# A change to a kernel

A Trainium2 kernel in raw Bass. Each change is traced through the code before it is run; then its result is given, and at the end why.

## The inputs

From the reference program:

~~~python
D_MODEL = 2048
BATCH = 1
SEQ = 256
DEPTH = 2
HEAD_DIM = 128
MIX_WIDTH = 2048
Q_BLOCK = 128
ROPE_THETA = 10000.0
EPS = 1e-6
MASKED = -1e30
FORCED = 1e9
NSA_HEADS = 8
NSA_KV_GROUPS = 2
NSA_CMP_LEN = 32
NSA_CMP_STRIDE = 16
NSA_CMP_HIDDEN = 256
NSA_SEL_LEN = 64
NSA_SEL_TOPN = 16
NSA_WINDOW = 512
DIFF_HEADS = 4
DIFF_QK_DIM = 64
DIFF_V_DIM = 128
DSA_HEADS = 12
DSA_KV_HEADS = 4
IDX_HEADS = 16
IDX_DIM = 64
DSA_TOPK_MAX = 256
MEM_HEADS = 4
MEM_LEN = 256
EVEN_SPLITS = (
    NSA_HEADS * HEAD_DIM,
    6 * NSA_KV_GROUPS * HEAD_DIM,
    NSA_HEADS * 3,
    NSA_HEADS * HEAD_DIM,
    DIFF_HEADS * 2 * DIFF_QK_DIM,
    DIFF_HEADS * 2 * DIFF_QK_DIM,
    DIFF_HEADS * DIFF_V_DIM,
    DIFF_HEADS * DIFF_V_DIM,
    MEM_HEADS * HEAD_DIM,
    MEM_HEADS * HEAD_DIM,
)
EVEN_IN = sum(EVEN_SPLITS)
ODD_IN = sum(ODD_SPLITS)
N_MIXERS = 2
N_ATTN_LAYERS = (DEPTH + N_MIXERS - 1) // N_MIXERS
N_RNN_LAYERS = DEPTH // N_MIXERS
GRID_W = 64
N_KV_HEADS = 4
CONV_W = 4
def setup_inputs(seed=0):
    out = dict(first_inputs(seed))
    for name, value in second_inputs(seed + 1).items():
        if name != "x":
            out[name + "_2"] = value
    return out
def setup_inputs(seed=0):
    import zlib
    import numpy as np
    out = dict(_drawn_inputs(seed))
    spreads = {}
    factors = {'mem_norm_gain': 8.0,
     'mem_qk_gain': 8.0,
     'nsa_qk_gain': 8.0,
     'diff_qk_gain': 4.472,
     'diff_lambda': 5.586,
     'diff_subln_gain': 4.977,
     'dsa_qk_gain': 8.0,
     'norm_mix_2': 3.554,
     'norm_ffn_2': 2.804,
     'attn_q_gain_2': 8.0,
     'attn_k_gain_2': 8.0,
     'rnn_b_a_2': 49.386,
     'rnn_b_i_2': 36.29,
     'rnn_conv_b_2': 3.407}
    for name, (base, spread) in spreads.items():
        noise = np.random.default_rng([zlib.crc32(name.encode()), seed]).standard_normal(out[name].shape)
        drawn = base * np.exp(spread * noise) if base else spread * noise
        out[name] = __import__('jax').numpy.asarray(drawn.astype(out[name].dtype))
    for name, factor in factors.items():
        out[name] = (out[name] * factor).astype(out[name].dtype)
    return out
~~~

## The kernel

This version passes the check below. Parts that the changes do not touch are left out, as marked.

~~~python
import math
from contextlib import ExitStack
import numpy as np
import concourse.bass as bass
import concourse.mybir as mybir
F32 = mybir.dt.float32
F32R = mybir.dt.float32r
BF16 = mybir.dt.bfloat16
ACT = mybir.ActivationFunctionType
ALU = mybir.AluOpType
AX = mybir.AxisListType.X
P = 128
T = 256
# ... lines 14 to 18 left out
DH = 128
NSA_H, NSA_G = 8, 2
NSA_R = NSA_H // NSA_G
DIFF_H, DIFF_D = 4, 64
# ... lines 23 to 26 left out
GQA_H, GQA_G = 16, 4
CMP_LEN, CMP_STRIDE, CMP_HID = 32, 16, 256
NCMP = (T - CMP_LEN) // CMP_STRIDE + 1
D_FF = 5632
FT = D_FF // P
CHUNK = 512
RAW = 4
# ... lines 34 to 38 left out
EVEN = dict(q=0, kc=1024, vc=1280, ks=1536, vs=1792, kw=2048, vw=2304, g=2560, z=2584,
            bq=3608, bk=4120, bv=4632, bz=5144, mq=5656, mz=6168)
# ... lines 41 to 54 left out
LAMBDA_INIT = 0.8 - 0.6 * math.exp(-0.3 * 0)
# ... lines 56 to 79 left out
    for half, tag in ((64, "128"), (32, "64")):
        put("cos" + tag, np.cos(angles(tok, half)))
        put("sin" + tag, np.sin(angles(tok, half)))
    last = np.zeros((64,), np.int64)
# ... lines 84 to 94 left out
class Signal:
    def __init__(self, ctx, nc, name, step=1):
        self.sem = ctx.enter_context(nc.semaphore(name))
        self.base = 0
        self.step = step
    def at(self, n):
        return (self.base + n) * self.step
    def advance(self, n):
        self.base += n
    def mark(self):
        return Mark(self.sem, self.base, self.step)
class Mark:
    def __init__(self, sem, base, step):
        self.sem, self.base, self.step = sem, base, step
    def at(self, n):
        return (self.base + n) * self.step
class Chain:
    def __init__(self, ctx, nc, name):
        self.sem = ctx.enter_context(nc.semaphore(name))
# ... lines 114 to 120 left out
def build(nc, i, out):
    ctx = ExitStack()
    with ctx:
# ... lines 124 to 128 left out
        def take(name, shape, dt=F32, offset=None):
# ... lines 130 to 157 left out
        e.CB, _ = take("causal_bf16", [P, P], BF16)
        e.IB, _ = take("ident_bf16", [P, P], BF16)
        e.NB, nb_off = take("topk_bias_bf16", [P, MT, T], BF16)
        e.LAM, _ = take("lambda", [P, 8])
# ... lines 162 to 184 left out
        e.turned = lambda q: e.PR[:, q % 2, (2048, 3608)[q // 2]:(2048, 3608)[q // 2] + 4 * T]
        e.PS = ctx.enter_context(nc.psum_tensor("psum", [P, 8, 512], F32))
# ... lines 187 to 198 left out
        e.s_hroot = Signal(ctx, nc, "s_hroot")
        e.s_hnorm = Signal(ctx, nc, "s_hnorm")
        e.s_roped = Signal(ctx, nc, "s_roped")
        e.s_turned = Signal(ctx, nc, "s_turned")
        e.s_quarterturned = Signal(ctx, nc, "s_quarterturned")
# ... lines 204 to 209 stand in the diff
        e.s_inverse = Signal(ctx, nc, "s_inverse")
        e.s_factor = Signal(ctx, nc, "s_factor")
        e.s_pturned = Signal(ctx, nc, "s_pturned")
        e.s_pcopied = Signal(ctx, nc, "s_pcopied")
        e.s_pv = Signal(ctx, nc, "s_pv")
# ... lines 215 to 226 left out
        e.s_first = Signal(ctx, nc, "s_first")
# ... lines 228 to 291 left out
        e.v_chain, e.a_chain, e.p_chain = (Chain(ctx, nc, f"s_{n}_chain") for n in ("vector", "scalar", "pool"))
# ... lines 293 to 297 left out
        flow.add(Gemm, evac="kv", prep=Summed(e, GC_MEM, [e.s_early] + [e.s_memt[b // 2] for b in range(1, 8)], STREAM), beside=Constants(e))
        even = Even(e)
        flow.add(Gemm, evac="proj", prep=Given(e, e.X[:], GC_NORM, e.s_x, [e.s_xt[b // 2] for b in range(8)], GIVEN_LEAD), post=even.heads, beside=even)
        flow.add(Gemm, evac="resid", prep=LateGated(e, even, [(EVEN["q"], EVEN["z"], 1024), (EVEN["bq"], EVEN["bz"], 512),
                                                              (EVEN["mq"], EVEN["mz"], 512)], MIXED_LEAD))
        odd = Odd(e)
        flow.add(Gemm, evac="proj", prep=Norm(e, e.X[:], GC_NORM + KT, lead=CHUNK_LEAD, quarters=(0, 1, 2)), post=odd.heads, beside=odd)
        flow.add(Gemm, evac="resid", prep=LateGated(e, odd, [(ODD["q"], ODD["z"], 1536), (ODD["mq"], ODD["mz"], 512)]))
        gqa = Gqa(e)
        flow.add(Gemm, evac="proj", prep=Norm(e, e.X[:], GC_MIX, lead=CHUNK_LEAD, quarters=(0, 1, 2)), post=gqa.heads, beside=gqa)
        proj = flow.stages[-1]
        flow.add(Gemm, evac="resid", prep=GqaTurn(e, gqa, proj), beside=GqaLate(gqa, proj.granules), order=LATE_QUARTER)
        flow.add(FfnUp, prep=Norm(e, e.X[:], GC_FFN, lead=CHUNK_LEAD, quarters=(0, 1, 2)))
        flow.add(FfnDown)
        rnn = Recurrent(e)
        flow.add(Gemm, evac="xy", prep=Norm(e, e.X[:], GC_MIX + KT, lead=HALF_LEAD), beside=rnn)
        flow.add(Gemm, evac="resid", prep=RnnTurn(e, rnn))
        flow.add(FfnUp, prep=Norm(e, e.X[:], GC_FFN + KT, lead=CHUNK_LEAD, quarters=(0, 1, 2)))
# ... lines 316 to 322 left out
        return dict(first=CHUNK, view=lambda c, q: v[:, q, :, bass.ds(c * CHUNK, CHUNK)])
    def chunked(w, chunks):
        v = w.rearrange("(q k p) n -> p q k n", p=P, k=4)
        return dict(first=chunks[0][1], chunks=chunks, view=lambda c, q: v[:, q, :, chunks[c][0]:chunks[c][0] + chunks[c][1]])
# ... lines 327 to 344 left out
def load(e, sp, g, dst, src, k=None):
    slot = k
# ... lines 347 to 349 left out
    sp.dma_start(dst, src).then_inc(e.s_load[slot].sem, 16)
# ... lines 351 to 357 left out
def arrived(e, eng, slot, rounds):
    eng.wait_ge(e.s_load[slot].sem, e.s_load[slot].at(rounds))
# ... lines 360 to 400 left out
class Stage:
# ... lines 402 to 413 left out
    def split_hi(self, act, j, slot, rounds, n=GRAN):
        e = self.e
        if not self.opening(j):
            act.wait_ge(self.load[slot].sem, self.load[slot].at(rounds))
        for b in range(2):
            if self.opening(j):
                self.prep.turn_hi(act, 0, (b,))
                if b == 0:
                    act.wait_ge(e.s_opening.sem, e.s_opening.at(1))
                    e.nc.scalar.activation(e.WH[0][:, 0:n // 4], e.RAW[0][:, 0:n // 4], ACT.Copy).then_inc(e.s_openhi.sem, 1)
                    act.wait_ge(e.s_opening_next.sem, e.s_opening_next.at(1))
                    e.nc.scalar.activation(e.WH[0][:, n // 4:n // 2], e.RAW[0][:, n // 4:n // 2], ACT.Copy).then_inc(self.hi.sem, 1)
# ... lines 426 to 430 left out
            e.nc.scalar.activation(e.WH[(2 * slot + b) % HL][:, 0:n // 2], e.RAW[slot][:, b * n // 2:(b + 1) * n // 2],
                                   ACT.Copy).then_inc(self.hi.sem, 1)
    def split_lo(self, dve, j, slot, n=GRAN, between=None):
# ... lines 434 to 458 left out
class Gemm(Stage):
    def __init__(self, e, prev, evac, prep=None, post=None, beside=None, order=()):
# ... lines 461 to 467 left out
        self.kind, self.post, self.last = evac, post, n - 1
# ... lines 469 to 474 left out
        self.evac = e.s_evac.mark()
# ... lines 476 to 483 left out
        at = 2 * ((self.first_bank + c) % 2)
# ... lines 485 to 489 left out
    def sync(self, sp):
        e = self.e
        for j, (c, q) in enumerate(self.order):
# ... lines 493 to 497 left out
            if self.opening(j):
                dst = e.RAW[0][:].rearrange("p (k n) -> p k n", n=w)
                for k, part in enumerate((e.s_opening, e.s_opening_next)):
                    sp.dma_start(dst[:, k:k + 1], self.view(c, q)[:, k:k + 1]).then_inc(part.sem, 16)
                self.prev.second(sp)
                sp.dma_start(dst[:, 2:4], self.view(c, q)[:, 2:4]).then_inc(e.s_load[0].sem, 16)
            elif not self.fetched(j):
                load(e, sp, self.g0 + j, e.RAW[j % 4][:, 0:4 * w].rearrange("p (k n) -> p k n", n=w), self.view(c, q), j % 4)
    def evacuate(self, eng, c):
# ... lines 507 to 509 left out
        if self.kind in ("proj", "xy", "kv"):
            if self.kind == "kv":
                dst = e.KV[:, c // 2][:, :, c % 2 * CHUNK:c % 2 * CHUNK + w]
            elif self.kind == "xy":
                dst = self.beside.tokens(c)
            else:
                dst = e.PR[:, :, x0:x0 + w]
# ... lines 517 to 584 left out
        for part in (self.prep, self.beside, self.post):
# ... lines 586 to 625 left out
class First(Stage):
# ... lines 627 to 631 left out
    def before_load(self, sp, j):
        e, i = self.e, self.e.i
        if j == 0:
            sp.dma_start(e.turned(0)[:, 0:2 * T], i["mem_turned"][:, 0:2 * T]).then_inc(e.s_early.sem, 16)
        if 0 < j < 4:
            sp.dma_start(e.turned(j), i["mem_turned"][:, 4 * j * T:4 * (j + 1) * T]).then_inc(e.s_memt[j].sem, 16)
        if j == 6:
            sp.dma_start(e.CT[:, P:CT_N], i["consts"][:, P:CT_N]).then_inc(e.s_const.sem, 16)
        if 8 <= j < 12:
# ... lines 641 to 645 left out
            sp.dma_start(e.turned(q), i["x_turned"][:, 4 * q * T:4 * (q + 1) * T]).then_inc(e.s_xt[q].sem, 16)
# ... lines 647 to 650 left out
    def second(self, sp):
        e = self.e
        sp.dma_start(e.turned(0)[:, 2 * T:4 * T], e.i["mem_turned"][:, 2 * T:4 * T]).then_inc(e.s_memt[0].sem, 16)
# ... lines 654 to 668 left out
class Constants:
# ... lines 670 to 685 left out
    def pool(self, pool):
# ... lines 687 to 691 left out
        for at, src in self.row_loads:
            pool.dma_start(e.G[:, at:at + src.shape[1]], src.to_broadcast([P, src.shape[1]])).then_inc(e.s_rows.sem, 16)
# ... lines 694 to 697 left out
    def scalar(self, act, s):
# ... lines 699 to 701 left out
        if s == self.LAMBDA:
            act.wait_ge(e.s_setup.sem, e.s_setup.at(1))
            nc.scalar.activation(e.LAM[:, 2:4], e.LAM[:, 0:2], ACT.Exp).then_inc(e.s_setup.sem, 1)
    def vector(self, dve, s):
        e, nc, ch = self.e, self.e.nc, self.e.v_chain
        if s == self.COPY:
# ... lines 708 to 711 left out
            ch(dve, nc.vector.tensor_copy(e.CB[:], e.CT[:, CT["causal"]:CT["causal"] + P]))
            ch(dve, nc.vector.tensor_copy(e.IB[:], e.CT[:, 0:P]))
            for at, n, f in ((GROW["mem"], DH, DH ** -0.5), (GROW["mem"] + 2 * DH, DH, DH ** -0.5),
                             (GROW["nsa"], DH, DH ** -0.5), (GROW["diff"], DIFF_D, DIFF_D ** -0.5),
                             (GROW["dsa"], DH, DH ** -0.5), (GROW["aq"], DH, DH ** -0.5),
                             (GROW["subln"], DH, 1.0 - LAMBDA_INIT)):
                ch(dve, nc.vector.tensor_scalar(e.G[:, at:at + n], e.G[:, at:at + n], float(f), None, ALU.mult))
            lam = e.G[:, GROW["lam"]:GROW["lam"] + 256].rearrange("p (a b d) -> p a b d", a=2, b=2)
            ch(dve, nc.vector.tensor_tensor(e.STAT[:, 0:128].rearrange("p (a d) -> p a d", a=2), lam[:, :, 0, :], lam[:, :, 1, :], ALU.mult))
            nc.vector.tensor_reduce(e.LAM[:, 0:2], e.STAT[:, 0:128].rearrange("p (a d) -> p a d", a=2), AX, ALU.add).then_inc(e.s_setup.sem, 1)
# ... lines 722 to 729 stand in the diff
        self.out, self.evac = e.s_out.mark(), prev.evac
        e.s_out.advance(4)
    def sync(self, sp):
        e = self.e
        dst = e.out[0].rearrange("(m p) d -> p m d", p=P)
        for part, (m, lo, hi) in enumerate(((slice(0, MT), 0, 2), (slice(0, 1), 2, 4), (slice(1, 2), 2, 3), (slice(1, 2), 3, 4))):
            cols = slice(lo * CHUNK, hi * CHUNK)
            sp.wait_ge(self.evac.sem, self.evac.at(part + 1))
            sp.dma_start(dst[:, m, cols], e.X[:, m, cols]).then_inc(self.out.sem, 16)
# ... lines 739 to 747 left out
        self.banks, self.mid_tensor, self.before = banks, mid_tensor, before
# ... lines 749 to 758 left out
class Turn:
# ... lines 760 to 763 left out
        self.turned, self.ahi, self.alo = e.s_turned.mark(), e.s_ahi.mark(), e.s_alo.mark()
# ... lines 765 to 770 left out
    def turn(self, pe, q):
        e = self.e
        for k in range(4 * q, 4 * q + 4):
            self.ready(pe, k)
            b = k // 2
            before = [x for x in range(b) if self.banks[x] == self.banks[b]]
            if k % 2 == 0 and before and before[-1] // 2 not in self.quarters:
                pe.wait_ge(self.alo.sem, self.alo.at(before[-1] + 1))
# ... lines 779 to 781 left out
            if k % 2:
                last.then_inc(self.turned.sem, 1)
# ... lines 784 to 790 left out
        if self.lead is not None and q in self.lead.mid_tensor:
            self.turn(pe, self.lead.mid_tensor[q])
    def after_tensor(self, pe, q):
        if self.lead is not None and q in self.lead.late_tensor:
# ... lines 795 to 802 left out
        if self.lead is not None and q in self.lead.late_halves:
# ... lines 804 to 811 left out
        if self.lead is not None and q in self.lead.late_halves:
# ... lines 813 to 827 left out
    def source(self, eng, b):
        eng.wait_ge(self.turned.sem, self.turned.at(b + 1 - 2 * len(self.quarters)))
# ... lines 830 to 859 left out
class Norm(Turn):
# ... lines 861 to 868 left out
    def source(self, eng, b):
        q = b // 2
        if q in self.quarters:
            eng.wait_ge(self.qturned.sem, self.qturned.at(self.quarters.index(q) + 1))
# ... lines 873 to 877 left out
    def blocks(self, dve, j):
        e = self.e
        for q, first, count in self.quarters and BLOCK_SLOTS[self.slots].get(j, ()):
            if first == 0:
                dve.wait_ge(*self.final[q])
            for n in range(first, first + count):
                rows, cols = divmod(n, 4)
                src = self.src[32 * rows:32 * rows + 32, :, q * CHUNK:(q + 1) * CHUNK].rearrange("p m (k x c) -> p m k x c", k=4, x=4)[:, :, :, cols, :]
                dst = e.XB[32 * cols:32 * cols + 32, 4 * q:4 * q + 4, :].rearrange("p k (m x t) -> p m k x t", m=MT, x=4)[:, :, :, rows, :]
# ... lines 887 to 909 left out
    def after_lo(self, dve, q):
        super().after_lo(dve, q)
        e = self.e
        if q == 3:
# ... lines 914 to 916 left out
            e.nc.vector.reciprocal(e.RS[:], self.rt).then_inc(self.scaled.sem, 1)
# ... lines 918 to 933 left out
class Summed(Given):
# ... lines 935 to 956 left out
    def sum_lo(self, dve, j):
# ... lines 958 to 962 left out
        if j == self.MEAN:
# ... lines 964 to 966 left out
            e.nc.vector.reciprocal(e.RS[:], self.rt).then_inc(self.scaled.sem, 1)
# ... lines 968 to 978 left out
        tiles = [val + t * P for val, gate, w in parts for t in range(w // P)]
# ... lines 980 to 984 left out
        self.evac, self.chunks = prev.evac, prev.chunks
# ... lines 986 to 998 left out
def heads(view, at, n, w=DH):
    return view[:, :, at:at + n * w].rearrange("p m (h d) -> p m h d", h=n)
class Heads:
# ... lines 1002 to 1004 left out
        self.evac, self.square, self.hsquare, self.hmean, self.hroot, self.hnorm = (
            s.mark() for s in (e.s_evac, e.s_square, e.s_hsquare, e.s_hmean, e.s_hroot, e.s_hnorm))
        self.chunks = [[] for _ in chunks]
        of = lambda x: [c for c, (x0, w) in enumerate(chunks) if x0 <= x < x0 + w][0]
        for col, count, w, gain, rot in groups:
# ... lines 1010 to 1038 left out
        out, at = [], c0
# ... lines 1040 to 1053 left out
        at = 64 + (job["index"] % 5 * 3 + kind) * 16
        return self.e.STAT[:, at:at + n]
    def scalar(self, act, c, q):
        e = self.e
        jobs = self.of(c)
        if q == 1 and jobs:
            act.wait_ge(self.evac.sem, self.evac.at(c + 1))
            if jobs[0]["index"]:
                act.wait_ge(self.hmean.sem, self.hmean.at(jobs[0]["index"]))
# ... lines 1063 to 1068 left out
        if q == 2:
            for job in jobs:
                act.wait_ge(self.hmean.sem, self.hmean.at(job["index"] + 1))
                e.nc.scalar.activation(self.stat(job, 1), self.stat(job, 0), ACT.Sqrt).then_inc(self.hroot.sem, 1)
    def vector(self, dve, c, q):
        e = self.e
        ch = e.v_chain
        for job in self.of(c):
            h, w = job["v"].shape[2:]
            if q == 1:
                dve.wait_ge(self.hsquare.sem, self.hsquare.at(job["index"] + 1))
# ... lines 1080 to 1082 left out
            if q == 2:
                dve.wait_ge(self.hroot.sem, self.hroot.at(job["index"] + 1))
# ... lines 1085 to 1094 left out
    def pool(self, pool):
        e = self.e
        ch = e.p_chain
        mult = lambda out, a, b: e.nc.gpsimd.tensor_tensor(out, a, b, ALU.mult)
        for n, job in enumerate(self.jobs):
# ... lines 1100 to 1105 left out
            else:
                pool.wait_ge(self.hnorm.sem, self.hnorm.at(job["index"] + 1))
# ... lines 1108 to 1124 left out
            elif job["rot"] is not None:
                if job["gain"] is not None:
                    ch(pool, last)
                cos, sin, pairs = job["rot"]
                half = w // (2 * pairs)
# ... lines 1130 to 1171 left out
def tab(e, name, pairs, a, half, h):
    t = e.CT[:, CT[name]:CT[name] + MT * pairs * half].rearrange("p (m a d) -> p m a d", m=MT, a=pairs)[:, :, a, :]
    return t.unsqueeze(2).to_broadcast([P, MT, h, half])
class Pairs:
    TURN, VALUES, STATS = 1, 2, 304
    def __init__(self, e, turns, pairs, E, PT):
        self.e, self.turns, self.pairs, self.E, self.PT = e, turns, pairs, E, PT
        self.at = {p["slot"]: n for n, p in enumerate(pairs)}
        self.order = sorted(turns)
        self.hturned, self.hcopied, self.score, self.negmax, self.exp, self.clamped, self.inverse, self.factor, self.pturned, self.pcopied, \
# ... lines 1182 to 1192 stand in the diff
    def final(self, slot):
        return self.stored.sem, self.stored.at(1 + max(n for s, n in self.at.items() if s <= slot))
    def turned(self, x):
        k = max(k for k, s in enumerate(self.order) if x in self.turns[s]["cols"])
        return self.hcopied.sem, self.hcopied.at(k + 1)
# ... lines 1198 to 1203 stand in the diff
        return self.e.PS[:, 5, :].rearrange("p (i k) -> p i k", i=2)[:, :, 0:self.pairs[n]["keys"]]
    def O(self, n):
        return self.e.PS[:, 6, 0:T].rearrange("p (i d) -> p i d", i=2)
# ... lines 1207 to 1217 stand in the diff
    def sync(self, sp, s):
        pass
    def pool(self, pool):
        pass
    def tensor(self, pe, s):
        e, nc = self.e, self.e.nc
        if s in self.turns:
            t, k = self.turns[s], self.order.index(s)
# ... lines 1226 to 1233 left out
            last.then_inc(self.hturned.sem, 1)
        if s in self.at:
            n = self.at[s]
            p = self.pairs[n]
            for ready in p["scores"]:
                pe.wait_ge(*ready)
            if n:
                pe.wait_ge(self.exp.sem, self.exp.at(2 * n))
            for i in range(2):
                last = nc.tensor.matmul(self.S(n)[:, i, :].rearrange("p (m k) -> p m k", k=P), p["q"][i], p["k"][i], start=True, stop=True)
                if p["mask"] is not None:
                    bias, k0 = p["mask"]
                    last = nc.tensor.matmul(self.S(n)[:, i, k0:k0 + bias.shape[-1]], e.IB[:], bias, start=False, stop=True, skip_group_check=True)
            last.then_inc(self.score.sem, 1)
        if self.VALUES and s - self.VALUES in self.at:
            n = self.at[s - self.VALUES]
            p = self.pairs[n]
            pe.wait_ge(self.pcopied.sem, self.pcopied.at(n + 1))
            if n:
# ... lines 1253 to 1259 stand in the diff
            last.then_inc(self.pv.sem, 1)
        if s - self.TURN in self.at:
            n = self.at[s - self.TURN]
# ... lines 1263 to 1269 stand in the diff
            last.then_inc(self.pturned.sem, 1)
    def scalar(self, act, s):
        e, nc = self.e, self.e.nc
        if s - 2 in self.at:
            n = self.at[s - 2]
            act.wait_ge(self.negmax.sem, self.negmax.at(n + 1))
            if n:
                act.wait_ge(self.pturned.sem, self.pturned.at(n))
            for i in range(2):
                nc.scalar.activation(self.E[:, i, 0:self.pairs[n]["keys"]], self.S(n)[:, i, :], ACT.Exp, bias=self.col(0, n)[:, i:i + 1],
                                     accum_out=self.col(1, n)[:, i:i + 1]).then_inc(self.exp.sem, 1)
        if s - 2 - self.TURN in self.at:
            n = self.at[s - 2 - self.TURN]
            act.wait_ge(self.pturned.sem, self.pturned.at(n + 1))
            self.copy(act, n)
        if s - 2 in self.turns:
            t, k = self.turns[s - 2], self.order.index(s - 2)
# ... lines 1287 to 1290 left out
    def between(self, dve, s):
        nc = self.e.nc
        if s - 2 in self.at:
            n = self.at[s - 2]
            if self.VALUES and n >= 4:
                dve.wait_ge(self.stored.sem, self.stored.at(n - 3))
            self.maxima(dve, n)
        if self.VALUES and s - 2 - self.VALUES in self.at:
            n = self.at[s - 2 - self.VALUES]
            p = self.pairs[n]
            dve.wait_ge(self.pv.sem, self.pv.at(n + 1))
            if n in self.factors:
                dve.wait_ge(self.factor.sem, self.factor.at(self.factors.index(n) + 1))
                r = self.col(4, n)
# ... lines 1305 to 1314 stand in the diff
                ins = nc.vector.scalar_tensor_tensor(p["dst"], self.O(n)[:, 1, :], r[:, 1:2], p["dst"], ALU.mult, ALU.add)
            else:
                ins = nc.vector.tensor_tensor(p["dst"], self.O(n), r.unsqueeze(2).to_broadcast([P, 2, DH]), ALU.mult)
# ... lines 1318 to 1332 stand in the diff
    QUADS, GROUPS = 4, CMP_LEN // 4
    FOLD, SECOND = (14, 22), (15, 23)
    STATS_AT = 368
    def __init__(self, e):
        c, pr, kv = EVEN, e.PR, e.KV[:, 0]
        self.e, self.heads = e, even_heads(e)
        evac = e.s_evac.mark()
        self.evac = evac
        head = lambda x, m: pr[:, m, x:x + DH]
        keys = lambda view, x: view[:, :, x:x + DH]
        turn = lambda view, x, ready, cols=None: dict(view=view[:, :, x:x + 2 * P], heads=2, ready=ready, cols=range(x, x + 2 * P) if cols is None else cols)
# ... lines 1344 to 1351 left out
        turns = {8: turn(kv, 0, [ready(None)], ()), 9: turn(kv, 256, [ready(None)], (None,)),
                 12: turn(pr, 0, [ready(0)]), 13: turn(pr, 256, [ready(0)]), 16: turn(pr, 512, [ready(512)]), 17: turn(pr, 768, [ready(512)]),
                 20: turn(pr, c["ks"], [ready(c["ks"])]), 23: turn(pr, c["kw"], [ready(c["kw"])]),
                 32: turn(pr, c["bq"], [ready(c["bq"])]), 33: turn(pr, c["bq"] + 256, [ready(c["bq"])]),
                 36: turn(pr, c["bk"], [ready(c["bk"])]), 37: turn(pr, c["bk"] + 256, [ready(c["bk"])]),
                 44: turn(pr, c["mq"], [ready(c["mq"]), (self.added.sem, self.added.at(2))]), 45: turn(pr, c["mq"] + 256, [ready(c["mq"])])}
        self.order, self.turns, self.hcopied = sorted(turns), turns, e.s_hcopied.mark()
        pairs = []
        for h in range(NSA_H):
            g = h // NSA_R * DH
            for m in range(MT):
                pairs.append(dict(slot=self.ATTEND + 2 * h + m, keys=(m + 1) * P, q=[head(h * DH, m)] * 2,
                                  k=[keys(pr, c[x] + g)[:, 0:m + 1, :] for x in ("ks", "kw")], v=[keys(pr, c[x] + g) for x in ("vs", "vw")],
# ... lines 1365 to 1380 stand in the diff
                              mask=None, scores=[self.turned(x), self.turned(None)], values=[], dst=keys(pr, x), sum=None, factor=None))
        buffers = pr[:, :, c["kc"]:c["kc"] + 512].rearrange("p j (i k) -> p j i k", i=2)
        super().__init__(e, turns, pairs, buffers[:, 0], buffers[:, 1])
        late = EVEN_CHUNKS[10][0]
        self.weights = [pr[:, :, x:x + 512] for x in (c["bz"], c["mz"], c["mq"], late + 312)]
        self.BLOCKS = pr[:, :, c["bq"]:c["bq"] + 1024].rearrange("p j (l x) -> p j l x", l=CMP_LEN)
        self.PARTS = pr[:, 0, c["bv"]:c["bv"] + 512].rearrange("p (j n) -> p j n", j=2)
        self.HIDT = pr[:, 1, c["bv"]:c["bv"] + 256].rearrange("p (j i g c) -> p j i g c", j=2, i=2, g=NSA_G)
        self.KC, self.SQ = (pr[0:64, 1, c["bv"] + x:c["bv"] + x + DH] for x in (256, 384))
# ... lines 1390 to 1410 left out
        two = s - self.COMPRESS - 4
# ... lines 1412 to 1419 left out
    def tensor(self, pe, s):
# ... lines 1421 to 1431 left out
        two = s - self.COMPRESS
# ... lines 1433 to 1448 left out
        if s in self.SECOND:
# ... lines 1450 to 1454 left out
            last.then_inc(self.second.sem, 1)
# ... lines 1456 to 1458 left out
        if s == self.CHOSEN:
            pe.wait_ge(self.compressed.sem, self.compressed.at(1))
            pe.wait_ge(*self.turned(768))
# ... lines 1462 to 1468 left out
        if s == self.PROBS:
            pe.wait_ge(self.cprob.sem, self.cprob.at(1))
            pe.wait_ge(*self.turned(EVEN["kw"]))
# ... lines 1472 to 1475 left out
        if s in self.ADDED:
# ... lines 1477 to 1479 left out
            if k >= 2:
                pe.wait_ge(*self.turned(EVEN["mq"] + 256))
# ... lines 1482 to 1489 left out
    def scalar(self, act, s):
# ... lines 1491 to 1494 left out
        if s - 1 in self.FOLD:
            j = self.FOLD.index(s - 1)
            act.wait_ge(self.group.sem, self.group.at((j + 1) * self.GROUPS))
            nc.scalar.activation(self.PARTS[:, j, :], e.PS[:, 6 - j, 0:CMP_HID], ACT.Copy).then_inc(self.parts.sem, 1)
# ... lines 1499 to 1504 left out
        if s == self.SECOND[0] + 2:
            act.wait_ge(self.second.sem, self.second.at(1))
# ... lines 1507 to 1514 left out
        if s == self.PROBS + 2:
            act.wait_ge(self.cturned.sem, self.cturned.at(1))
            for m in range(MT):
                nc.scalar.activation(self.ECT(m), e.PS[0:64, 6 + m, :], ACT.Copy).then_inc(self.ccopied.sem, 1)
        n = MT * DIFF_H
        if s == self.SUBLAYER:
            act.wait_ge(*super().final(self.DIFF + 7))
# ... lines 1522 to 1527 left out
        at = self.STATS_AT + (2 * k + m) * 8
        return self.e.STAT[:, at:at + 8]
    def vector(self, dve, s):
# ... lines 1531 to 1572 left out
        if s == self.SECOND[1] + 2:
            dve.wait_ge(self.second.sem, self.second.at(2))
            nc.vector.tensor_copy(e.VC[:], e.PS[0:64, 4, 128:128 + DH]).then_inc(self.compressed.sem, 1)
        shape = [P, NSA_R, NSA_G, NCMP]
# ... lines 1577 to 1622 left out
class Odd(Pairs):
    UNITS = {9: (0, 3), 10: (1, 3), 12: (0, 0), 13: (1, 0), 17: (0, 1), 18: (1, 1), 19: (0, 2), 20: (1, 2)}
    TWICE, SELECT, ATTEND, MEMORY = 9, 23, 31, 43
    def __init__(self, e):
        c, pr, kv = ODD, e.PR, e.KV[:, 1]
        self.e, self.heads = e, odd_heads(e)
        evac = e.s_evac.mark()
        head = lambda x, m: pr[:, m, x:x + DH]
        keys = lambda view, x: view[:, :, x:x + DH]
# ... lines 1632 to 1634 left out
        self.copied, self.index, self.relu, self.accumulated, self.biased = (
            s.mark() for s in (e.s_twice, e.s_index, e.s_relu, e.s_accumulated, e.s_biased))
# ... lines 1637 to 1646 left out
        values = [(evac.sem, evac.at(8))]
        pairs = []
        for h in range(0, DSA_H, 2):
            for m in range(MT):
                n = (m + 1) * P
                pairs.append(dict(slot=self.ATTEND + h + m, keys=n, q=[head(x * DH, m) for x in (h, h + 1)],
                                  k=[keys(pr, c["k"] + x // 3 * DH)[:, 0:m + 1, :] for x in (h, h + 1)],
                                  v=[keys(pr, c["v"] + x // 3 * DH) for x in (h, h + 1)], mask=(e.NB[:, m, 0:n], 0),
                                  scores=[self.turned(h * DH), self.turned(c["k"] + (h + 1) // 3 * DH), (self.biased.sem, self.biased.at(1))], values=values,
                                  dst=pr[:, m, h * DH:(h + 2) * DH].rearrange("p (i d) -> p i d", i=2), sum=None, factor=None))
        for h in range(MEM_H):
            x = c["mq"] + h * DH
            pairs.append(dict(slot=self.MEMORY + h, keys=T, q=[head(x, m) for m in range(MT)], k=[keys(kv, h * DH)] * 2, v=[keys(kv, 512 + h * DH)] * 2,
                              mask=None, scores=[self.turned(x), self.turned(None)], values=[], dst=keys(pr, x), sum=None, factor=None))
# ... lines 1661 to 1667 left out
        self.evac = evac
# ... lines 1669 to 1677 left out
    def tensor(self, pe, s):
        e, nc = self.e, self.e.nc
        super().tensor(pe, s)
        if s in self.UNITS:
# ... lines 1682 to 1688 left out
            for a in range(2):
                for b in range(2):
                    rows = slice(64 * b, 64 * b + 64)
# ... lines 1692 to 1742 left out
        both = lambda step: ch(dve, [step(m) for m in range(MT)][-1])
# ... lines 1744 to 1755 left out
class Gqa(Pairs):
    SCORES, TURN, VALUES = 12, 1, None
    LATE = {26: 12, 27: 13, 28: 14, 29: 15}
    HALVES = {29: 6, 31: 7}
    def __init__(self, e):
        pr = e.PR
        self.e, self.heads = e, gqa_heads(e)
        k0, v0 = GQA_H * DH, (GQA_H + GQA_G) * DH
# ... lines 1764 to 1770 left out
        keys = lambda x: pr[:, :, x:x + DH]
        pairs = []
        for h in range(GQA_H):
            k = k0 + h // (GQA_H // GQA_G) * DH
            pairs.append(dict(slot=self.SCORES + h, keys=T, q=[pr[:, m, h * DH:(h + 1) * DH] for m in range(MT)], k=[keys(k)] * 2, mask=None,
                              scores=[self.turned(h * DH), self.turned(k0), self.turned(k0 + 256)], sum=None, factor=None))
# ... lines 1777 to 1779 left out
        self.evac, self.normed, self.tables = e.s_evac.mark(), e.s_normed.mark(), e.s_tables.mark()
# ... lines 1781 to 1787 left out
        at = kt * T + i * P
# ... lines 1789 to 1795 left out
    def values(self, pe, h, bank):
# ... lines 1797 to 1821 left out
class GqaTurn(Turn):
# ... lines 1823 to 1838 left out
    def half(self, pe, h):
# ... lines 1840 to 1844 left out
        last = self.gqa.values(pe, h, self.banks[b])
# ... lines 1846 to 1896 left out
class FfnUp(Stage):
# ... lines 1898 to 1920 left out
    def scalar(self, act):
        e = self.e
        def body(f):
            first = isinstance(f, int)
# ... lines 1925 to 1953 left out
    def turn(self, dve, f, first, count):
# ... lines 1955 to 1957 left out
        for n in range(first, first + count):
            rows, cols = divmod(n, 4)
            src = e.HID[32 * rows:32 * rows + 32, :, :].rearrange("p m (k x c) -> p m k x c", k=4, x=4)[:, :, :, cols, :]
            dst = e.HT[32 * cols:32 * cols + 32, 4 * f:4 * f + 4, :].rearrange("p k (m x t) -> p m k x t", m=MT, x=4)[:, :, :, rows, :]
# ... lines 1962 to 1968 left out
    def vector(self, dve):
        for f in range(self.n):
            for g in range(8):
                slot = 2 * (g - 2)
# ... lines 1973 to 1984 left out
    def tensor(self, pe):
        e, prep = self.e, self.prep
        def products(f, part):
            first = isinstance(f, int) and f == 0
# ... lines 1989 to 2014 left out
class FfnDown(Stage):
# ... lines 2016 to 2019 left out
        self.evac = e.s_evac.mark()
        self.part = e.s_part.mark()
# ... lines 2022 to 2029 left out
        at = KT - 4 if isinstance(j, int) and j == self.n - 1 else 0
# ... lines 2031 to 2109 left out
    def products(self, kk, h, m, hh, hl, q, s, at, first=False, final=False, part=None):
# ... lines 2111 to 2119 left out
    def tensor(self, pe):
        up = self.prev
        final = self.n - 1
        def body(j):
            hh, hl = self.tiles(j)
            for q in range(4):
                first = isinstance(j, int) and j == 0 and q == 0
# ... lines 2127 to 2144 left out
        at = lambda h, k: (2 * (2 + h) + k) % HL
# ... lines 2146 to 2161 left out
class Recurrent:
# ... lines 2163 to 2267 left out
    def vector(self, dve, s):
# ... lines 2269 to 2276 left out
        if k is not None:
            for b in range(2):
                n = 2 * k + b
                dve.wait_ge(self.centre.sem, self.centre.at(n + 1))
                for tap, shift in ((0, 2), (1, 1), (3, -1)):
                    for j in range(2):
                        at = 2 * n + j
                        dst = e.XC[:, at, max(shift, 0):T + min(shift, 0)]
# ... lines 2285 to 2348 left out
        self.evac = prev.evac
# ... lines 2350 to 2416 left out
COLUMNS = ["norm_gain", "mem_norm_gain", "norm_mix_2", "norm_ffn_2", "rnn_conv_w_2", "rnn_conv_b_2", "rnn_b_a_2", "rnn_b_i_2",
           "rnn_lambda_2", "nsa_cmp_pos"]
def columns(inputs):
    rows = [np.asarray(inputs[name]).reshape(-1, P) for name in COLUMNS] + [np.ones((1, P), np.float32)]
    return np.ascontiguousarray(np.concatenate(rows).T)
def turned(a):
    return np.ascontiguousarray(np.asarray(a)[0].reshape(T, KT, P).transpose(2, 1, 0).reshape(P, KT * T))
# ... lines 2424 to 2437 left out
~~~

## The check

Each version is built for the chip and then run in the instruction-level simulator with its race detector on. The run must end, and the outputs must be finite and agree with the reference within bounds. A version can fail by a data race, a semaphore race, a deadlock, NaN or inf, wrong values, a read of memory that it has not written, or a refusal by the build. The simulator fills memory that was never written with NaN and refuses most reads of bytes that still belong to an earlier tile.

## Change 1, to the kernel above

~~~diff
--- before.py
+++ after.py
@@ -204,6 +204,7 @@
         e.s_ahi = Signal(ctx, nc, "s_ahi")
         e.s_alo = Signal(ctx, nc, "s_alo")
         e.s_score = Signal(ctx, nc, "s_score")
+        e.s_mixed = Signal(ctx, nc, "s_mixed")
         e.s_negmax = Signal(ctx, nc, "s_negmax")
         e.s_exp = Signal(ctx, nc, "s_exp")
         e.s_clamped = Signal(ctx, nc, "s_clamped")
@@ -722,8 +723,8 @@
         if s == self.LAMBDA:
             dve.wait_ge(e.s_setup.sem, e.s_setup.at(2))
             ch(dve, nc.vector.tensor_tensor(e.LAM[:, 4:5], e.LAM[:, 3:4], e.LAM[:, 2:3], ALU.subtract))
-            for i in (6, 7):
-                nc.vector.tensor_scalar(e.LAM[:, i:i + 1], e.LAM[:, 4:5], -LAMBDA_INIT, None, ALU.add)
+            nc.vector.memset(e.LAM[:, 6:7], 1.0)
+            nc.vector.tensor_scalar(e.LAM[:, 7:8], e.LAM[:, 4:5], -LAMBDA_INIT, None, ALU.add)
 class Store(Stage):
     def __init__(self, e, prev):
         super().__init__(e, prev, 0)
@@ -1182,11 +1183,12 @@
             self.pv, self.first, self.stored = (s.mark() for s in (e.s_hturned, e.s_hcopied, e.s_score, e.s_negmax, e.s_exp, e.s_clamped, e.s_inverse,
                                                                    e.s_factor, e.s_pturned, e.s_pcopied, e.s_pv, e.s_first, e.s_stored))
         self.factors = [n for n, p in enumerate(pairs) if p["factor"] is not None]
+        self.blends, self.mixed = [n for n, p in enumerate(pairs) if p["sum"] == "mixed"], e.s_mixed.mark()
         self.sums = [n for n, p in enumerate(pairs) if p["sum"] == "pair"]
     def end(self):
         e, n = self.e, len(self.pairs)
         for s, k in ((e.s_hturned, len(self.turns)), (e.s_hcopied, len(self.turns)), (e.s_exp, 2 * n), (e.s_factor, len(self.factors)),
-                     (e.s_first, len(self.sums))):
+                     (e.s_first, len(self.sums)), (e.s_mixed, len(self.blends))):
             s.advance(k)
         for s in (e.s_score, e.s_negmax, e.s_clamped, e.s_inverse, e.s_pturned, e.s_pcopied, e.s_pv, e.s_stored):
             s.advance(n)
@@ -1198,6 +1200,8 @@
     def col(self, kind, n):
         at = self.STATS + (n % 4 * 5 + kind) * 2
         return self.e.STAT[:, at:at + 2]
+    def sides(self, n):
+        return 1 if n in self.blends else 2
     def S(self, n):
         return self.e.PS[:, 4, :].rearrange("p (i k) -> p i k", i=2)[:, :, 0:self.pairs[n]["keys"]]
     def TP(self, n):
@@ -1207,11 +1211,14 @@
     def flipped(self, n, i, kt):
         return self.TP(n)[:, i, kt * P:(kt + 1) * P]
     def ready(self, n):
+        if n in self.blends:
+            return self.mixed.sem, self.mixed.at(self.blends.index(n) + 1)
         return self.exp.sem, self.exp.at(2 * n + 2)
     def copy(self, act, n):
         if n:
             act.wait_ge(self.pv.sem, self.pv.at(n))
-        self.e.nc.scalar.activation(self.PT[:, :, 0:self.pairs[n]["keys"]], self.TP(n), ACT.Copy).then_inc(self.pcopied.sem, 1)
+        i = slice(0, self.sides(n))
+        self.e.nc.scalar.activation(self.PT[:, i, 0:self.pairs[n]["keys"]], self.TP(n)[:, i], ACT.Copy).then_inc(self.pcopied.sem, 1)
     def maxima(self, dve, n):
         dve.wait_ge(self.score.sem, self.score.at(n + 1))
         self.e.nc.vector.tensor_reduce(self.col(0, n), self.S(n), AX, ALU.max, negate=True).then_inc(self.negmax.sem, 1)
@@ -1253,7 +1260,7 @@
                 pe.wait_ge(self.stored.sem, self.stored.at(n))
             for ready in p["values"]:
                 pe.wait_ge(*ready)
-            for i in range(2):
+            for i in range(self.sides(n)):
                 for kt in range(p["keys"] // P):
                     last = nc.tensor.matmul(self.O(n)[:, i, :], self.PT[:, i, kt * P:(kt + 1) * P], p["v"][i][:, kt, :], start=(kt == 0),
                                             stop=(kt == p["keys"] // P - 1))
@@ -1263,7 +1270,7 @@
             pe.wait_ge(*self.ready(n))
             if n:
                 pe.wait_ge(self.pcopied.sem, self.pcopied.at(n))
-            for i in range(2):
+            for i in range(self.sides(n)):
                 for kt in range(self.pairs[n]["keys"] // P):
                     at = slice(kt * P, (kt + 1) * P)
                     last = nc.tensor.transpose(self.flipped(n, i, kt), self.E[:, i, at], e.CT[:, 0:P])
@@ -1305,10 +1312,8 @@
             else:
                 dve.wait_ge(self.inverse.sem, self.inverse.at(n + 1))
                 r = self.col(3, n)
-            if p["sum"] == "before":
-                dve.wait_ge(self.stored.sem, self.stored.at(n))
-                for i in range(2):
-                    ins = nc.vector.scalar_tensor_tensor(p["dst"][:, i, :], self.O(n)[:, i, :], r[:, i:i + 1], p["dst"][:, i, :], ALU.mult, ALU.add)
+            if p["sum"] == "mixed":
+                ins = nc.vector.tensor_copy(p["dst"], self.O(n)[:, 0, :])
             elif p["sum"] == "pair":
                 nc.vector.tensor_scalar(p["dst"], self.O(n)[:, 0, :], r[:, 0:1], None, ALU.mult).then_inc(self.first.sem, 1)
                 dve.wait_ge(self.first.sem, self.first.at(self.sums.index(n) + 1))
@@ -1318,15 +1323,24 @@
             ins.then_inc(self.stored.sem, 1)
     def vector(self, dve, s):
         e, nc = self.e, self.e.nc
-        if s - 2 - self.TURN in self.at:
-            n = self.at[s - 2 - self.TURN]
-            dve.wait_ge(self.exp.sem, self.exp.at(2 * n + 2))
-            nc.vector.tensor_scalar(self.col(2, n), self.col(1, n), 1e-30, None, ALU.max).then_inc(self.clamped.sem, 1)
-            dve.wait_ge(self.clamped.sem, self.clamped.at(n + 1))
-            nc.vector.reciprocal(self.col(3, n), self.col(2, n)).then_inc(self.inverse.sem, 1)
-            if n in self.factors:
-                dve.wait_ge(self.inverse.sem, self.inverse.at(n + 1))
-                nc.vector.tensor_tensor(self.col(4, n), self.col(3, n), self.pairs[n]["factor"], ALU.mult).then_inc(self.factor.sem, 1)
+        if s - 2 - self.TURN in self.at and self.at[s - 2 - self.TURN] not in self.blends:
+            self.sums_inverted(dve, self.at[s - 2 - self.TURN])
+        if s - 2 in self.at and self.at[s - 2] in self.blends:
+            n = self.at[s - 2]
+            self.sums_inverted(dve, n)
+            dve.wait_ge(self.factor.sem, self.factor.at(self.factors.index(n) + 1))
+            first, second = (self.E[:, i, 0:self.pairs[n]["keys"]] for i in range(2))
+            e.v_chain(dve, nc.vector.tensor_scalar(first, first, self.col(4, n)[:, 0:1], None, ALU.mult))
+            nc.vector.scalar_tensor_tensor(first, second, self.col(4, n)[:, 1:2], first, ALU.mult, ALU.add).then_inc(self.mixed.sem, 1)
+    def sums_inverted(self, dve, n):
+        nc = self.e.nc
+        dve.wait_ge(self.exp.sem, self.exp.at(2 * n + 2))
+        nc.vector.tensor_scalar(self.col(2, n), self.col(1, n), 1e-30, None, ALU.max).then_inc(self.clamped.sem, 1)
+        dve.wait_ge(self.clamped.sem, self.clamped.at(n + 1))
+        nc.vector.reciprocal(self.col(3, n), self.col(2, n)).then_inc(self.inverse.sem, 1)
+        if n in self.factors:
+            dve.wait_ge(self.inverse.sem, self.inverse.at(n + 1))
+            nc.vector.tensor_tensor(self.col(4, n), self.col(3, n), self.pairs[n]["factor"], ALU.mult).then_inc(self.factor.sem, 1)
 class Even(Pairs):
     COMPRESS, CHOSEN, PROBS, ATTEND, DIFF, MEMORY, SUBLAYER = 6, 18, 25, 24, 40, 48, 52
     ADDED = {42: (0, 0), 43: (1, 0), 46: (0, 1), 47: (1, 1)}
@@ -1365,16 +1379,14 @@
                                   mask=(e.CB[:], m * P), scores=[self.turned(h * DH), self.turned(c["kw"]), (self.compressed.sem, self.compressed.at(2))],
                                   values=[(evac.sem, evac.at(6)), (self.ccopied.sem, self.ccopied.at(2))], dst=head(h * DH, m), sum="pair",
                                   factor=pr[:, m, c["g"] + 3 * h + 1:c["g"] + 3 * h + 3]))
-        for h in range(0, DIFF_H, 2):
-            q, k, v = ([c[x] + (h + i) * DH for i in range(2)] for x in ("bq", "bk", "bv"))
+        halves = [slice(part * DIFF_D, (part + 1) * DIFF_D) for part in range(2)]
+        for h in range(DIFF_H):
+            q, k, v = (c[x] + h * DH for x in ("bq", "bk", "bv"))
             for m in range(MT):
-                for part in range(2):
-                    rows = slice(part * DIFF_D, (part + 1) * DIFF_D)
-                    pairs.append(dict(slot=self.DIFF + 2 * h + 2 * m + part, keys=(m + 1) * P, q=[pr[rows, m, x:x + DH] for x in q],
-                                      k=[pr[rows, 0:m + 1, x:x + DH] for x in k], v=[keys(pr, x) for x in v], mask=(e.CB[:], m * P),
-                                      scores=[self.turned(q[0]), self.turned(k[0])], values=[(evac.sem, evac.at(9))],
-                                      dst=pr[:, m, q[0]:q[0] + 2 * DH].rearrange("p (i d) -> p i d", i=2), sum="before" if part else None,
-                                      factor=e.LAM[:, 6:8] if part else None))
+                pairs.append(dict(slot=self.DIFF + 2 * h + m, keys=(m + 1) * P, q=[pr[rows, m, q:q + DH] for rows in halves],
+                                  k=[pr[rows, 0:m + 1, k:k + DH] for rows in halves], v=[keys(pr, v)], mask=(e.CB[:], m * P),
+                                  scores=[self.turned(q), self.turned(k)], values=[(evac.sem, evac.at(9))],
+                                  dst=pr[:, m, q:q + DH], sum="mixed", factor=e.LAM[:, 6:8]))
         for h in range(MEM_H):
             x = c["mq"] + h * DH
             pairs.append(dict(slot=self.MEMORY + h, keys=T, q=[head(x, m) for m in range(MT)], k=[keys(kv, h * DH)] * 2, v=[keys(kv, 512 + h * DH)] * 2,
~~~

### Trace

1. Hunks in order.
- New signal `s_mixed`, step 1.
- `LAM[:, 6:7]` becomes a memset of 1.0; `LAM[:, 7:8]` keeps the subtract-and-add value.
- `blends` lists the pairs with `sum == "mixed"`; mark `mixed`; `end` advances it by `len(blends)`.
- `sides(n)` is 1 for blends, else 2.
- `ready(n)` for blends waits on `mixed` instead of `exp`.
- `copy` moves only side 0 of `TP` (bank 5) to `PT` for blends.
- The value matmuls (bank 6) and transposes (bank 5) run over `sides(n)`.
- `between`: the "before" branch and its `stored` wait go; "mixed" copies `O(n)[:, 0, :]` to `dst`.
- `vector`: the sums move into `sums_inverted`; blends run them one slot earlier, then rewrite `E[:, 0]` in place.
- DIFF pairs: one head per pair, `q` and `k` sliced to `halves` rows 0:64 and 64:128, one `v`, `dst` of 128 columns.

2. Pair numbers and slots. NSA has 8×2 = 16 pairs, n = 0..15, slots 24..39. DIFF before: h in (0, 2), slot 40+2h+2m+part, so 40..47. DIFF now: 40+2h+m, h = 0..3, again 40..47, n = 16..23. MEM is n = 24..27, slots 48..51. Does `final(self.DIFF + 7)` still name the last DIFF pair? Slot 47 gives n = 23, `stored.at(24)`, unchanged.

3. Semaphore supply. `Signal` takes one more `nc.semaphore`. The Trainium skill (Trainium Kernel Development and Optimization) gives 256 per core; the full list of signals is left out, and one more is small growth.

4. Arithmetic. `LAM[:, 4:5]` = `LAM[3] - LAM[2]`, so `LAM[7]` = −(e0 − e1 + init) = −λ. `factor` = (1, −λ); `col(4)` = (1/s0, −λ/s1). The blend gives `E0/s0 − λ·E1/s1`, then one value product. This equals the old sum of part 0 and part 1. `dst` columns `q:q+DH` are the same bytes per head as before. The memset of `LAM[:, 6:7]` takes the place of a write to the same bytes on VectorE, read at the same stage as before; its neighbour writes column 7, a different element.

5. Order of counted signals on VectorE. `clamped`, `inverse` and `factor` must rise in pair order. s = 42: first branch has `at[39]` = 15, not a blend, so `sums_inverted(15)`; second branch has `at[40]` = 16, so `sums_inverted(16)`. s = 43: `at[40]` = 16 is skipped, `at[41]` = 17 runs. s = 49: n = 23 runs. s = 50: `at[47]` skipped, `at[48]` = 24 not a blend, nothing. s = 51: `sums_inverted(24)`. The order 15, 16, …, 24 holds, each once. `factors` is now n = 0..23, and `factor.at(index + 1)` = n+1 follows that order. `mixed` rises 8 times, 1..8.

6. Deadlock in the new chain? For slot σ, pair n: `between(σ+2)` does `maxima(n)`; ScalarE at σ+2 waits `negmax.at(n+1)`, `pturned.at(n)` and issues exp; `vector(σ+2)` waits `exp.at(2n+2)` and raises `mixed`; TensorE at σ+1 issues scores(n+1) behind `exp.at(2n+2)`, values(n−1), then transposes(n) behind `mixed`. VectorE's `between(σ+3)` needs score(n+1), already issued ahead of those transposes. This closes if `between(s)` precedes `vector(s)`; the caller is left out.

7. In-place rewrite of `E`. exp(n) writes `E` after `pturned.at(n)`. The blend reads it after `exp.at(2n+2)`. `v_chain` stands between the two VectorE operations. Transposes wait on `mixed`. exp(n+1) waits `pturned.at(n+1)`, which follows `mixed`, so the read of `second` is done by then. Both SBUF inputs start at partition 0. The ordering is complete.

8. Stat columns. `col(4, n)` repeats at n+4. Readers of `col(4, 16)` end at `mixed` 1; `col(4, 20)` is written after exp(20), far behind it through `pturned`. For `col(·, 16)` against pair 12: `between` waits `stored.at(n - 3)` = 13 before `maxima(16)`.

9. The removed `stored.at(n)` wait. It guarded part 1 reading the `dst` that part 0 wrote; each `dst` now has one writer. TensorE still waits `stored.at(n)` before overwriting bank 6. Does `dst` overwrite a `q` still needed? Pair (h, m) writes `pr[:, m, q:q+DH]`, read only by its own scores, which precede `pv`. Side 1 of `TP`, `PT` and `O` is neither written nor read for blends. `p["v"][0]` exists.

10. The score matmuls. The loop stays `for i in range(2)`. All four write bank 4: `S(n)[:, i, :]` is columns 0:keys for i = 0 and 256:256+keys for i = 1. For n = 16 (keys 128, k0 0):
- mm1: operands on rows 0:64, output all 128 partitions, columns 0:128, `start=True`.
- mm2: `e.IB[:]`, rows 0:128, columns 0:128, accumulates.
- mm3: operands on rows 64:128, columns 256:384, `start=True`.
- mm4: rows 0:128, columns 256:384.
No wait stands between them; only mm4 increments `score`.

11. Was this so before? Old pairs used one `rows` slice for both i, so both K = 64 matmuls sat in one row tile, and the next pair, on the other rows, waited `exp.at(2 * n)`. The new pairs put row tile 0 and row tile 64 in one bank with nothing between them but mm2. The Trainium skill (TensorE: Matmul & The Clock Gate) states that the row of the tile position follows the operands' start partition, and that matmuls on distinct row groups run concurrently while starting and ending in program order. The Trainium skill (PSUM — Partial Sum Buffer) states that different row tiles may not access one bank at the same time, that software must synchronise them, and that different columns of one bank and quadrant still collide. mm1 and mm3 both cover all four quadrants of bank 4.

12. Does mm2 close it? It spans all 128 rows and lies between them in the queue, but it carries no semaphore and mm3 waits on nothing. Program-order completion says mm1 ends before mm3 ends, not before mm3 starts writing. That a full-array matmul drains the earlier tile, the Trainium skill does not say. No printed line orders mm1's completion ahead of mm3. The written-bits are harmless: mm3's start clears the bank after group 0 is finished.

13. Weighing. Values, counts and the SBUF ordering close (steps 4–9). The one open item is the pair of writes to bank 4 from row tiles 0 and 64, present at every DIFF pair and first met at slot 40, n = 16. The doubt is whether mm2 counts as a separator. The forecast is a PSUM bank conflict reported as a data race.

Verdict before the run: it fails with a data race (chance of passing: 38 in 100).

### Result

The version failed with a data race.

~~~text
PsumBankConflict: PSUM bank conflict (core 0): PE WRITE(psum) and the earlier PE WRITE(psum) both use PSUM bank 4, partitions 0-31, and nothing orders them: the earlier instruction is PE instruction #1690 and engine PE is only synchronized with PE instructions through #1665. PSUM collision: two Tensor Engine matmuls from different row tiles (stationary operands at SBUF partitions 0 and 64, tiling mode 64x128) write the same PSUM bank quadrant (partitions 0-127 and 0-127) without ordering. The PE array runs different row tiles of one tiling mode concurrently; on trn2 this is NRT error 1004 (PSUM_COLLISION) at 4 or more fp32 columns per matmul and silently wrong sums at 1-2 columns.
Prior Instruction I-11161 :  PE Matmult wait:S[s_exp]>=32 out=[dt.float32@psum_set+2048:[[4096, 128], [1, 128]]] in=[dt.float32@proj_64_set+4120:[[13360, 64], [1, 128]], dt.float32@proj_64_set+3608:[[13360, 64], [1, 128]]] start_tensor_calc=True stop_tensor_calc=True tile_size=(64, 128) tile_position=(0, 0) 
Current Instruction I-11163 :  PE Matmult out=[dt.float32@psum_set+2304:[[4096, 128], [1, 128]]] in=[dt.float32@proj_64_set+859160:[[13360, 64], [1, 128]], dt.float32@proj_64_set+858648:[[13360, 64], [1, 128]]] start_tensor_calc=True stop_tensor_calc=True tile_size=(64, 128) tile_position=(64, 0) 
~~~

## Trying a fix

Steps 10 to 12 found it: I-11161 (mm1, rows 0) and I-11163 (mm3, rows 64) write bank 4, with PE synchronized only through #1665, short of #1690. Repair: in blends, PE must wait for side 0's completion before side 1; a new counter leaves `score` counting pairs.

~~~diff
--- before.py
+++ after.py
@@ -206,4 +206,5 @@
         e.s_score = Signal(ctx, nc, "s_score")
         e.s_mixed = Signal(ctx, nc, "s_mixed")
+        e.s_halved = Signal(ctx, nc, "s_halved")
         e.s_negmax = Signal(ctx, nc, "s_negmax")
         e.s_exp = Signal(ctx, nc, "s_exp")
@@ -1185,9 +1186,10 @@
         self.factors = [n for n, p in enumerate(pairs) if p["factor"] is not None]
         self.blends, self.mixed = [n for n, p in enumerate(pairs) if p["sum"] == "mixed"], e.s_mixed.mark()
+        self.halved = e.s_halved.mark()
         self.sums = [n for n, p in enumerate(pairs) if p["sum"] == "pair"]
     def end(self):
         e, n = self.e, len(self.pairs)
         for s, k in ((e.s_hturned, len(self.turns)), (e.s_hcopied, len(self.turns)), (e.s_exp, 2 * n), (e.s_factor, len(self.factors)),
-                     (e.s_first, len(self.sums)), (e.s_mixed, len(self.blends))):
+                     (e.s_first, len(self.sums)), (e.s_mixed, len(self.blends)), (e.s_halved, len(self.blends))):
             s.advance(k)
         for s in (e.s_score, e.s_negmax, e.s_clamped, e.s_inverse, e.s_pturned, e.s_pcopied, e.s_pv, e.s_stored):
@@ -1248,4 +1250,7 @@
                 pe.wait_ge(self.exp.sem, self.exp.at(2 * n))
             for i in range(2):
+                if i and n in self.blends:
+                    last.then_inc(self.halved.sem, 1)
+                    pe.wait_ge(self.halved.sem, self.halved.at(self.blends.index(n) + 1))
                 last = nc.tensor.matmul(self.S(n)[:, i, :].rearrange("p (m k) -> p m k", k=P), p["q"][i], p["k"][i], start=True, stop=True)
                 if p["mask"] is not None:
~~~

The increment sits on the bias matmul of side 0, and matmuls complete in order, so the wait puts mm1 before mm3. Both ends are on PE, so no cycle arises; `halved` rises 1 to 8 and each later increment follows the previous wait. The next pair's row change is already behind `exp`. Remaining risks are one more semaphore and a fault in left-out lines that the abort hid; both look smaller than the evidence for a pass. Chance of passing: 86 in 100.

The patched version passed the check.

The run confirms that the wait on `halved` orders the two writes to bank 4 and that the rest of the change holds in the simulator; the patched version was not run on a chip. The patch cures the fault. The second 64-row score matmul of a DIFF pair now waits until the first and its mask matmul have completed. The `mixed` blend and the single value product stay.

## Why change 1 failed

The deciding rule is in the message and in the Trainium skill (PSUM — Partial Sum Buffer): different row tiles may not write one bank at once, and software must synchronise them. Before the change both matmuls of a DIFF pair shared one `rows` slice, and the next pair, on the other rows, waited on `exp.at(2 * n)`.

Overlap on a chip means error 1004; whether the intervening full-row matmul prevents that overlap there was not run.

The trace in hindsight. Step 11 decided it, by setting the old shared `rows` slice against the new `halves`. The message bears out steps 10 and 11: the first DIFF pair, bank 4, and row tiles 0 and 64.

The failing run settles the doubt of steps 12 and 13 for the checker only: the mask matmul does not order the two writes. The patched version keeps the `mixed` chain and passes, which settles step 6's deadlock doubt and step 3's semaphore count for this check. Steps 3 and 6 rested on left-out lines (the signal list, the caller's order), and step 7 on the left-out body of `Chain`.

To carry over. When a change moves a matmul's operands to another start partition, list the row tile and PSUM bank of each nearby matmul. Writes from two different row tiles of one tiling mode to one bank and quadrant must be ordered by an explicit drain or a wait that follows the first one's completion, directly or through another engine as `exp` does between pairs. For the checker this holds even at disjoint columns and with a full-row matmul queued in between.
